# A change to a kernel

A Trainium2 kernel in raw Bass. Each change is traced through the code before it is run; then its result is given, and at the end why.

## The inputs

From the reference program:

~~~python
D_MODEL = 2048
BATCH = 1
SEQ = 256
DEPTH = 1
GRID_W = 64
CTX_LEN = 256
EPS = 1e-6
N_MOD = 6
D_MIX = D_MODEL
D_FOURIER = D_MIX // 2
N_FOURIER_GROUPS = 4
FOURIER_GROUP = D_FOURIER // N_FOURIER_GROUPS
D_SSM = D_MIX - D_FOURIER
SSM_HEAD_DIM = 64
SSM_HEADS = D_SSM // SSM_HEAD_DIM
SSM_GROUPS = 2
SSM_STATE = 128
SSM_CONV = 3
SSM_CHUNK = 128
D_BC = SSM_GROUPS * SSM_STATE
D_XBC = D_SSM + 2 * D_BC
OFF_Z = D_FOURIER
OFF_XBC = OFF_Z + D_SSM
OFF_DT = OFF_XBC + D_XBC
D_IN_PROJ = OFF_DT + 2 * SSM_HEADS
PEER_HEADS = 8
PEER_TOPK = 16
PEER_N_KEYS = 128
PEER_EXPERTS = PEER_N_KEYS * PEER_N_KEYS
PEER_KEY_DIM = 128
PEER_HALF = PEER_KEY_DIM // 2
PEER_TOKEN_BLOCK = 128
kernel_name = 'fourier_ssd_peer_hybrid_dit'
~~~

The reference program's inputs, by name, type and shape:

~~~text
x: float32 [1, 256, 2048]
c: float32 [1, 2048]
ctx: float32 [1, 256, 2048]
c_ctx: float32 [2048]
w_mod: float32 [1, 2048, 12288]
b_mod: float32 [1, 12288]
g_pre_mix: float32 [1, 2048]
g_post_mix: float32 [1, 2048]
g_pre_ffn: float32 [1, 2048]
g_post_ffn: float32 [1, 2048]
w_in: float32 [1, 2048, 3616]
w_fmix: float32 [1, 4, 256, 256]
conv_w: float32 [1, 3, 1536]
conv_b: float32 [1, 1536]
dt_bias_f: float32 [1, 16]
dt_bias_b: float32 [1, 16]
a_log_f: float32 [1, 16]
a_log_b: float32 [1, 16]
d_skip_f: float32 [1, 16]
d_skip_b: float32 [1, 16]
ssm_norm_w: float32 [1, 1024]
w_out: float32 [1, 2048, 2048]
w_query: float32 [1, 2048, 1024]
sub_keys_1: float32 [1, 8, 128, 64]
sub_keys_2: float32 [1, 8, 128, 64]
expert_u: float32 [1, 16384, 2048]
expert_v: float32 [1, 16384, 2048]
~~~

## The kernel

This version passes the check below. Parts that the changes do not touch are left out, as marked.

~~~python
from contextlib import ExitStack
import concourse.bass as bass
from concourse import mybir
F32 = mybir.dt.float32
U32 = mybir.dt.uint32
ALU = mybir.AluOpType
ACT = mybir.ActivationFunctionType
AX = mybir.AxisListType
P = 128
D = 2048
KT = D // P
NQ = 512
EPS = 1e-6
HEADS, HD = 16, 64
OFF_XBC, OFF_DT = 2048, 3584
XBLK, BBLK, NBLK = 8, 10, 12
GROUPS = 4
PH = 8
TOPK = 16
NKEYS = 128
UNITS = 2 * PH
# ... lines 22 to 26 left out
MASKED = -1e30
LOWEST = -3.0e38
C_C, C_CTX, C_BMOD, C_GPM, C_GQM, C_GPF, C_GQF, C_CW, C_CB, C_NW = 0, 16, 32, 128, 144, 160, 176, 192, 228, 240
NCOL = 248
K_ID, K_ONE, K_TU, K_TL, K_MF, K_MB = range(6)
NCST = 6
KIB = 256
RING = ([("scale", n) for n in range(4)]
        + [("in", OFF_XBC + n * NQ) for n in range(3)]
        + [("in", n * NQ) for n in range(4)]
        + [("out", n * NQ) for n in range(4)]
        + [("query", n * NQ) for n in range(2)])
R_XBC, R_FZ, R_OUT, R_QUERY = 4, 7, 11, 15
AHEAD = 4
SHIFTS = 8
SHIFT_AFTER = [3, 2, 3]
# ... lines 43 to 51 stand in the diff
          cols_in, rows_in, cst_in, dft_in, iota_in, out):
    with ExitStack() as ctx:
        arena = ctx.enter_context(nc.sbuf_tensor("arena", [P, 207 * KIB], F32))
        PS = ctx.enter_context(nc.psum_tensor("PS", [P, 8, NQ], F32))
        def sem(name):
            return ctx.enter_context(nc.semaphore(name))
        def at(kib, words):
            assert int(kib * KIB) + words <= 207 * KIB
            return arena[:, int(kib * KIB):int(kib * KIB) + words]
# ... lines 61 to 65 left out
        dt_raw, dt_abs, dt, adt, cum, wst, ecum, dec = [at(72 + 0.5 * i, 128) for i in range(8)]
# ... lines 67 to 71 left out
        AT = at(84, 1024).rearrange("p (b n) -> p b n", b=2)
        catF = at(88, 2048).rearrange("p (k t) -> p k t", k=8)
# ... lines 74 to 80 stand in the diff
        xs = at(136, 4096).rearrange("p (t c) -> p t c", t=4)
        brow = at(152, 1024).rearrange("p (t g n) -> p t g n", t=4, g=2)
        BT = at(156, 1024).rearrange("p (g t) -> p g t", g=2)
# ... lines 84 to 89 left out
        Grow = [at(96, D), at(104, D), at(170, D), at(162, D)]
# ... lines 91 to 99 left out
        cst = at(184, NCST * P).rearrange("p (m n) -> p m n", m=NCST)
        misc = at(187.5, 896)
        temp = at(191, 16 * KIB)
        modrow = [temp[:, 512 * i:512 * i + 512] for i in range(2)]
        s2pad = temp[:, 1032:1544].rearrange("p (k c) -> p k c", c=32)
        convin = [temp[:, 516 * i:516 * i + 516].rearrange("p (s t) -> p s t", s=2) for i in range(2)]
        convmid = [temp[:, 1032 + 512 * i:1544 + 512 * i].rearrange("p (s t) -> p s t", s=2) for i in range(2)]
        convout = [temp[:, 2056 + 512 * i:2568 + 512 * i].rearrange("p (s t) -> p s t", s=2) for i in range(2)]
# ... lines 108 to 114 stand in the diff
        cand, cand_cut = ex[:, 640:896], ex[:, 896:1152]
        used = [0]
        def small(n, space=misc, dtype=F32):
            a = used[0]
            used[0] += n
            assert used[0] <= 896
            return space.bitcast(dtype)[:, a:a + n] if dtype != F32 else space[:, a:a + n]
        cols = small(NCOL)
        s2 = small(2 * KT).rearrange("p (k c) -> p k c", c=2)
# ... lines 124 to 131 stand in the diff
        xsq, fsq, fss = small(2), small(8), small(2)
        warm = small(1)
        nmax = small(2)
        esum = small(2)
        beta = small(2 * AHEAD).rearrange("p (b s) -> p b s", s=2)
        fixed = small(48)
# ... lines 138 to 152 left out
        ident, ones = cst[:, K_ID, :], cst[:, K_ONE, :]
        def dth(v):
            return v.rearrange("p (d t h) -> p d t h", d=2, t=4)
# ... lines 156 to 159 left out
        small_in = sem("small_in")
        row_in = [sem(f"row_in{t}") for t in range(4)]
        mid_in, late_in = sem("mid_in"), sem("late_in")
        keys_in = sem("keys_in")
        ring_in = [sem(f"ring_in{s}") for s in range(2)]
        piece_in = [sem(f"piece_in{i}") for i in range(2)]
        tail_in = [sem(f"tail_in{s}") for s in range(MORE_TAILS)]
        act_order, dve_order, pool_order = sem("act_order"), sem("dve_order"), sem("pool_order")
        s2_ready, ssq_ready, var_ready, std_ready = sem("s2_ready"), sem("ssq_ready"), sem("var_ready"), sem("std_ready")
        xn_ready, xt_ps, ht_evac = sem("xn_ready"), sem("xt_ps"), sem("ht_evac")
        mod_ps, modrow_evac, modT_ps, ht_mod = sem("mod_ps"), sem("modrow_evac"), sem("modT_ps"), sem("ht_mod")
        pads, s2pad_ready = sem("pads"), sem("s2pad_ready")
        shift_in = [sem(f"shift_in{s}") for s in range(3)]
        shf_ready, betapart_ready = sem("shf_ready"), sem("betapart_ready")
        shift_ps, ht_shift, beta_ps, beta_ready = sem("shift_ps"), sem("ht_shift"), sem("beta_ps"), sem("beta_ready")
        xbc_ps, convin_evac, convmid_ready, cv_ready = sem("xbc_ps"), sem("convin_evac"), sem("convmid_ready"), sem("cv_ready")
        tr_ps, row_evac = sem("tr_ps"), sem("row_evac")
        tail_used, col_ps = sem("tail_used"), sem("col_ps")
# ... lines 178 to 190 stand in the diff
            "h2T_ps", "h2T_evac", "q_ps", "q_evac", "keys_zero", "sc_ps", "sc_evac")]
        u_in = [sem(f"u_in{s}") for s in range(NU)]
        v_in = [sem(f"v_in{s}") for s in range(NU)]
        early_in = [sem(f"early_in{s}") for s in range(EARLY)]
        nmax_ready, eexp_ready, idx_ready, gate_ready = sem("nmax_ready"), sem("eexp_ready"), sem("idx_ready"), sem("gate_ready")
        u_used, v_used, coef_ready, pool_go = sem("u_used"), sem("v_used"), sem("coef_ready"), sem("pool_go")
        gelu_ready, esum_ready, coef_done, route_copy, route_step, dve_go = [sem(n) for n in (
            "gelu_ready", "esum_ready", "coef_done", "route_copy", "route_step", "dve_go")]
        tailc_ready, dtpart_ready = sem("tailc_ready"), sem("dtpart_ready")
        acc_ps, fsq_ready, out_ready, out_done = [sem(n) for n in (
            "acc_ps", "fsq_ready", "out_ready", "out_done")]
        block = ctx.enter_context(nc.Block())
        def chain(eng, order):
            count = [0]
            def step(ins):
                count[0] += 1
                ins.then_inc(order, 1)
                eng.wait_ge(order, count[0])
# ... lines 209 to 229 left out
        def _(sp):
            wide = {"in": w_in, "out": w_out, "query": w_query}
            def ring_load(j):
                i = j - 2
                if i >= R_OUT:
                    sp.wait_ge(wo_ps, 2 * (i - R_OUT + 1))
                elif i >= R_FZ:
                    sp.wait_ge(h_ps, 2 * (i - R_FZ + 1))
                elif i == R_XBC:
                    sp.wait_ge(beta_ps, 1)
                elif i > R_XBC:
                    sp.wait_ge(xbc_ps, 4 * (i - R_XBC + 1))
                elif j == R_XBC + 1:
                    sp.wait_ge(shift_ps, SHIFTS)
                elif i >= 0:
                    sp.wait_ge(mod_ps, i + 1)
                name, c0 = RING[j]
                if name == "scale":
                    src = w_mod[4 * P * c0:4 * P * (c0 + 1), D:2 * D].rearrange("(k p) n -> p k n", p=P)
                    for i in range(PIECES):
                        sp.dma_start(wmod_slot[j % 2][:, i:i + 1], src[:, i:i + 1]).then_inc(ring_in[j % 2], 16)
                    return
                src = wide[name].rearrange("(k p) n -> p k n", p=P)[:, :, c0:c0 + NQ]
                for i in range(PIECES):
                    part = slice(i * KT // PIECES, (i + 1) * KT // PIECES)
                    sp.dma_start(wring[j % 2][:, part], src[:, part]).then_inc(piece_in[min(i, 1)] if j == R_XBC else ring_in[j % 2], 16)
            for dst, src in ((cols, cols_in), (cst[:, 0:K_TU], cst_in[:, 0:K_TU]), (rowv, rows_in.to_broadcast([P, 128])), (fixed, iota_in)):
                sp.dma_start(dst, src).then_inc(small_in, 16)
            ring_load(0)
            for t in range(2):
                sp.dma_start(xrow[t], x[t * P:(t + 1) * P, :]).then_inc(row_in[t], 16)
            ring_load(1)
            for t in range(2):
                sp.dma_start(ctxrow[t], ctx_in[t * P:(t + 1) * P, :]).then_inc(row_in[2 + t], 16)
            for j in range(2, R_XBC + 1):
                ring_load(j)
            for i in range(SHIFTS):
                if i >= 3:
                    sp.wait_ge(shift_ps, i - 2)
                elif i:
                    sp.wait_ge(mod_ps, 4)
                else:
                    sp.wait_ge(xt_ps, 16)
                src = w_mod[2 * P * i:2 * P * (i + 1), 0:D].rearrange("(k p) n -> p k n", p=P)
                sp.dma_start(shift_slot[i % 3], src).then_inc(shift_in[i % 3], 16)
            ring_load(R_XBC + 1)
            sp.wait_ge(xn_ready, 2)
            sp.dma_start(dtw, w_in.rearrange("(k p) n -> p k n", p=P)[:, :, OFF_DT:OFF_DT + 32]).then_inc(mid_in, 16)
            sp.dma_start(cst[:, K_TU:], cst_in[:, K_TU:]).then_inc(mid_in, 16)
            for j in range(R_XBC + 2, R_FZ + 1):
# ... lines 280 to 298 stand in the diff
                sp.wait_ge(out_ready, i + 1)
                sp.dma_start(out[t * P:(t + 1) * P, part], xrow[t][:, part]).then_inc(out_done, 16)
            sp.wait_ge(out_done, 2 * PARTS * 16)
        @block.gpsimd
        def _(pool):
# ... lines 304 to 308 left out
            def tail_load(s, half, k, slots=tail_slot):
                src = w_mod[bass.ds(k * P, P), bass.ds(half * 1024 + 4096, 1024)]
                nc.gpsimd.dma_start(slots[s], src).then_inc(tail_in[s], 16)
            pool.wait_ge(shift_ps, SHIFTS)
            for k in range(KT):
                if k >= MORE_TAILS:
                    pool.wait_ge(tail_used, k - MORE_TAILS + 1)
                tail_load(k % MORE_TAILS, 0, k)
            with pool.Fori(1, 4) as half:
                for k in range(KT):
                    pool.wait_ge(tail_used, half * KT + (k - MORE_TAILS + 1))
# ... lines 320 to 353 left out
            for k in range(KT):
                if k >= TAILS:
                    pool.wait_ge(tail_used, 4 * KT + k - TAILS + 1)
                tail_load(k % TAILS, 4, k, tail_late)
            pool.wait_ge(yg_ready, 2)
            pool.wait_ge(y_ps, 2)
            with pool.Fori(5, 8) as half:
                for k in range(KT):
                    pool.wait_ge(tail_used, half * KT + (k - TAILS + 1))
                    pool.sem_inc(pool_go, 1)
                    tail_load(k % TAILS, half, k)
            pool.wait_ge(col_ps, 5)
# ... lines 366 to 370 left out
            pool.wait_ge(col_ps, 8)
            for n in range(2 * TOPK):
                if n % TOPK == 0:
                    pool.wait_ge(idx_ready, n // TOPK + 1)
                if n == EARLY - 1:
                    pool.wait_ge(h2_ready, 2)
# ... lines 377 to 383 stand in the diff
                    if first and u == 0 and j == NU - EARLY:
                        eng.wait_ge(u_used, 2 * TOPK)
# ... lines 386 to 402 left out
        def _(act):
            step = chain(act, act_order)
            A = nc.scalar.activation
            act.wait_ge(small_in, 16 * N_SMALL)
            A(s2[:, :, 0], cols[:, C_C:C_C + KT], ACT.Silu).then_inc(s2_ready, 1)
# ... lines 408 to 454 left out
            def rows_out(b):
                act.wait_ge(tr_ps, b + 1)
                src = PS[:, 2 + b % 2, :].rearrange("p (t c) -> p t c", t=4)
                dst = xs[:, :, b * P:(b + 1) * P] if b < XBLK else brow[:, :, b - XBLK, :]
                A(dst, src, ACT.Copy).then_inc(row_evac, 1)
            for b in range(NBLK + 2):
# ... lines 461 to 466 left out
                if b == DT_AT + 1:
                    act.wait_ge(dt_ps, 1)
                    A(dtpart, PS[:, 7, :], ACT.Copy).then_inc(dtpart_ready, 1)
                    act.wait_ge(dtabs_ready, 1)
                    step(A(dt_abs, dt_abs, ACT.Exp))
                    step(A(rowv[:, 32:64], rowv[:, 32:64], ACT.Exp))
                    A(dt_abs, dt_abs, ACT.Ln, bias=1.0).then_inc(ln_ready, 1)
                if b == DT_AT + 3:
                    act.wait_ge(cum_ps, 1)
                    A(cum, PS[:, 6, 0:128], ACT.Copy).then_inc(cum_ready, 1)
                    act.wait_ge(cum_ready, 1)
                    A(ecum, cum, ACT.Exp).then_inc(dec_ready, 1)
# ... lines 479 to 484 stand in the diff
                    act.wait_ge(tail_used, 4 * KT)
                act.wait_ge(h_ps, j + 1)
                dst = (frow if j < 4 else zrow)[t][:, c * NQ:(c + 1) * NQ]
                A(dst, PS[:, j % 2, :], ACT.Copy if j < 4 else ACT.Silu).then_inc(h_evac, 1)
# ... lines 489 to 494 stand in the diff
            fz_out(0)
            act.wait_ge(st_ps, 1)
            A(SFA.rearrange("p (a b) -> p a b", a=2), PS[:, 6:8, :], ACT.Copy).then_inc(st_used, 1)
# ... lines 498 to 500 left out
            act.wait_ge(st_ps, 3)
            A(SBA.rearrange("p (a b) -> p a b", a=2), PS[:, 6:8, :], ACT.Copy).then_inc(st_used, 1)
# ... lines 503 to 508 stand in the diff
            fz_out(7)
            def pq_out(g):
# ... lines 511 to 513 left out
                A(PQ, PS[:, 0:2, :], ACT.Copy).then_inc(pq_evac, 1)
            def at_out(g):
                act.wait_ge(at_ps, g + 1)
                A(AT, PS[:, 2:4, :], ACT.Copy).then_inc(at_evac, 1)
            def yf_out(g):
                act.wait_ge(yf_ps, g + 1)
                A(catF[:, 2 * g:2 * g + 2, :], PS[:, 4, :].rearrange("p (b t) -> p b t", b=2), ACT.Copy).then_inc(yf_evac, 1)
            def y_squares(c):
                act.wait_ge(yg_ready, c + 1)
                for g in range(2):
                    A(zrow[c][:, g * NQ:(g + 1) * NQ], yssm[c][:, g * NQ:(g + 1) * NQ], ACT.Square,
                      accum_out=gsq[:, 2 * c + g:2 * c + g + 1]).then_inc(gsq_ready, 1)
# ... lines 526 to 534 left out
            def wo_out(n, t):
                act.wait_ge(wo_ps, 2 * n + t + 1)
                ps = PS[:, (n % 2) * 2 + t, :]
# ... lines 538 to 546 stand in the diff
            def x1_norm(t):
                act.wait_ge(x1_ready, t + 1)
# ... lines 549 to 551 left out
            act.wait_ge(yt_ps, 2)
            act.wait_ge(tail_used, 5 * KT)
# ... lines 554 to 561 stand in the diff
            y_norm(1)
            def h2T_out(t):
                for q in range(4):
                    act.wait_ge(h2T_ps, 4 * t + q + 1)
                    A(h2T[t][:, 4 * q:4 * q + 4, :], PS[:, q, :].rearrange("p (k t) -> p k t", k=4),
                      ACT.Copy).then_inc(h2T_evac, 1)
            def scores_out(u):
                act.wait_ge(sc_ps, u + 1)
                if u % PH == 0:
                    act.wait_ge(h2_ready, 2) if u else act.wait_ge(x1_ready, 2)
                A(scores[:, u, :], PS[:, 6 + u % 2, 0:256], ACT.Copy).then_inc(sc_evac, 1)
# ... lines 573 to 576 left out
            for u in range(UNITS):
                t, h = divmod(u, PH)
                act.wait_ge(q_ps, u + 1)
                A(qT[:, h, t * P:(t + 1) * P], PS[:, 4 + u % 2, 0:P], ACT.Copy).then_inc(q_evac, 1)
                if u != 1:
                    scores_out(max(u - 1, 0))
                if u == 0:
# ... lines 584 to 593 stand in the diff
                    if g == 0:
                        eng.wait_ge(gate_ready, u + 1)
                    A(gelu[:, p, GR * g:GR * g + GR], dots[:, p, GR * g:GR * g + GR], ACT.Gelu).then_inc(gelu_ready, 1)
                    eng.wait_ge(gelu_ready, u * (TOPK // GR) + g + 1)
                    for j in range(GR * g, GR * g + GR):
                        A(coef[:, p, j:j + 1], gelu[:, p, j:j + 1], ACT.Copy, scale=gate[:, p, j:j + 1]).then_inc(coef_done, 1)
                    eng.wait_ge(coef_done, u * TOPK + GR * (g + 1))
                    for j in range(GR * g, GR * g + GR):
                        if not (type(u) is int and u * TOPK + j < 8):
                            eng.wait_ge(v_used, u * TOPK + (j - 7))
                        A(diag_slot[j % 8], ident, ACT.Copy, scale=coef[:, p, j:j + 1]).then_inc(coef_ready, 1)
                    if g == 1 and not (type(u) is int and u in (0, UNITS - 1)):
                        softmax_exp(u + 1, 1 - p)
            def after_block(eng, blk):
                if blk:
                    A(warm, ones[:, 0:1], ACT.Sqrt)
                for b in range(4):
                    eng.wait_ge(acc_ps, 3 * blk + b + 1) if b < 3 else eng.wait_ge(v_used, (blk + 1) * PH * TOPK)
# ... lines 612 to 617 left out
        def _(dve):
            step = chain(dve, dve_order)
            V = nc.vector
            tt, stt, ts = V.tensor_tensor, V.scalar_tensor_tensor, V.tensor_scalar
            step(V.memset(s2pad, 0.0))
            dve.wait_ge(s2_ready, 2)
            V.tensor_copy(s2pad[:, :, 0:2], s2).then_inc(s2pad_ready, 1)
            dve.wait_ge(ssq_ready, 4)
            ts(rstd, ssq, 1.0 / D, EPS, ALU.mult, ALU.add).then_inc(var_ready, 1)
            dve.wait_ge(std_ready, 1)
            step(V.reciprocal(rstd, rstd))
            for t in range(4):
                if t >= 2:
                    dve.wait_ge(xt_ps, 4 * (t - 1))
                ts(xn[t % 2], (xrow + ctxrow)[t], rstd[:, t:t + 1], None, ALU.mult).then_inc(xn_ready, 1)
# ... lines 633 to 643 left out
            for k in range(KT):
                for s in range(2):
                    ts(hT[:, s, k, :], hT[:, s, k, :], scl[:, s, k:k + 1], None, ALU.mult).then_inc(ht_mod, 1)
# ... lines 647 to 651 left out
            def tail_tiles(n0, n1):
                for n in range(n0, n1):
                    half, k = divmod(n, KT)
                    slot = n % (MORE_TAILS if half < 4 else TAILS)
                    times = n // MORE_TAILS + 1 if half < 4 else 4 * KT // MORE_TAILS + (n - 4 * KT) // TAILS + 1
                    dve.wait_ge(tail_in[slot], 16 * times)
                    acc, tile = tail_acc[half], (tail_late if half == 4 else tail_slot)[slot]
                    if k == 0:
                        if half in (2, 3, 7):
                            dve.wait_ge(col_ps, {2: 1, 3: 2, 7: 6}[half])
                        if half == 4:
                            dve.wait_ge(st_ps, 6)
                        ins = ts(acc, tile, s2[:, k, 0:1], None, ALU.mult)
                    else:
                        ins = stt(acc, tile, s2[:, k, 0:1], acc, ALU.mult, ALU.add)
                    ins.then_inc(tail_used, 1)
                    dve.wait_ge(tail_used, n + 1)
            def conv(b):
# ... lines 670 to 673 left out
                src, mid = convin[b % 2], convmid[b % 2][:, 0:ns, :]
# ... lines 675 to 680 left out
            for k in range(KT):
                for s in range(2):
                    ts(hT[:, s, k, :], hT[:, s, k, :], shf[:, s, k:k + 1], None, ALU.add).then_inc(ht_shift, 1)
                if k == KT // 2 - 1:
                    dve.wait_ge(beta_ps, 2)
                    V.tensor_copy(beta, PS[:, 6, 0:P].rearrange("p (b s) -> p b s", b=AHEAD)[:, :, 0:2]).then_inc(beta_ready, 1)
            for b in range(NBLK):
                conv(b)
                if b == DT_AT + 1:
# ... lines 690 to 694 left out
                    stt(dt_abs, dt_raw, -1.0, dt_raw, ALU.mult, ALU.min).then_inc(dtabs_ready, 1)
                    dve.wait_ge(ln_ready, 1)
                    step(stt(dt, dt_raw, 0.0, dt_abs, ALU.max, ALU.add))
                    for d in range(2):
                        ea = rowv[:, 32 + 16 * d:48 + 16 * d].unsqueeze(1).to_broadcast([P, 4, HEADS])
                        stt(dth(adt)[:, d], dth(dt)[:, d], -1.0, ea, ALU.mult, ALU.mult).then_inc(adt_ready, 1)
                if b == DT_AT + 3:
                    dve.wait_ge(cum_ready, 1)
                    tt(wst, PS[:, 6, 128:256], cum, ALU.subtract).then_inc(dif_ready, 1)
                    dve.wait_ge(dec_ready, 3)
                    tt(wst, wst, dt, ALU.mult).then_inc(wst_ready, 1)
# ... lines 706 to 722 stand in the diff
                dve.wait_ge(e_ready, i + 1)
                dve.wait_ge(gt_evac, 1)
                e4 = E[d].rearrange("p (g h l) -> p g h l", g=2, h=8)
                for g in range(2):
                    gt = GT[:, g, c, :].unsqueeze(1).to_broadcast([P, 8, P])
                    tt(e4[:, g], e4[:, g], gt, ALU.mult).then_inc(m_ready, 1)
            def st_update(n, new, old):
# ... lines 730 to 733 left out
                tt(n2, n2, PS[:, 6:8, :], ALU.add).then_inc(st_used, 1)
                dve.wait_ge(st_used, n + 1)
            def y_add(c):
                dve.wait_ge(y_ps, c + 1)
                dve.wait_ge(y_init, c + 1)
                y2 = yssm[c].rearrange("p (a b) -> p a b", a=2)
                tt(y2, y2, PS[:, 6:8, :], ALU.add).then_inc(y_used, 1)
                dve.wait_ge(y_used, c + 1)
            def o_add(i):
                c, d = divmod(i, 2)
                dve.wait_ge(o_ps, i + 1)
                tt(heads(R[:, 0:1024]), PS[:, 6:8, :].rearrange("p b (h c) -> p (b h) c", c=HD),
                   per_head(ecum, d, c), ALU.mult).then_inc(o_used, 1)
# ... lines 747 to 750 left out
            def y_gate(c):
                dve.wait_ge(h_evac, 8)
                tt(yssm[c], yssm[c], zrow[c], ALU.mult).then_inc(yg_ready, 1)
                if c:
                    tail_tiles(64, 80)
                dve.wait_ge(gsq_ready, 2 * c + 2)
                rs = grs[:, 2 * c:2 * c + 2]
                ts(rs, gsq[:, 2 * c:2 * c + 2], 1.0 / NQ, EPS, ALU.mult, ALU.add).then_inc(gvar_ready, 1)
                dve.wait_ge(gstd_ready, c + 1)
                step(V.reciprocal(rs, rs))
                for g in range(2):
# ... lines 762 to 774 stand in the diff
            d_make(1)
# ... lines 776 to 785 stand in the diff
            d_make(3)
            m_make(3)
# ... lines 788 to 794 left out
            def yt_out(c):
                dve.wait_ge(yt_ps, c + 1)
                nw = cols[:, C_NW:C_NW + 8].unsqueeze(2).to_broadcast([P, 8, P])
                src = PS[:, 2 + 4 * c:4 + 4 * c, :].rearrange("p b (k t) -> p (b k) t", t=P)
# ... lines 799 to 823 stand in the diff
                dve.wait_ge(wo_evac, 7 + t)
                r = yss[:, t:t + 1]
# ... lines 826 to 832 stand in the diff
            def x1_variance(t):
                dve.wait_ge(xsq_ready, t + 1)
                ts(xsq[:, t:t + 1], xsq[:, t:t + 1], 1.0 / D, EPS, ALU.mult, ALU.add).then_inc(xvar_ready, 1)
            def h2_make(t):
# ... lines 837 to 846 stand in the diff
            def top16(vals, inds, src, cut, go):
                go(V.max(vals[:, 0:8], src))
                go(V.max_index(inds[:, 0:8], vals[:, 0:8], src))
                go(V.match_replace(cut, vals[:, 0:8], src, LOWEST))
                go(V.max(vals[:, 8:16], cut))
                go(V.max_index(inds[:, 8:16], vals[:, 8:16], cut))
# ... lines 853 to 860 left out
            def pick_keys(eng, u, p):
                eng.wait_ge(sc_evac, u + 1 if type(u) is int and u <= 1 else UNITS)
# ... lines 863 to 866 left out
                V.tensor_copy(s_cur.unsqueeze(1), scores[:, u:u + 1, :] if type(u) is int else scores[:, bass.ds(u, 1), :]).then_inc(route_copy, 1)
# ... lines 868 to 920 left out
            def after_block(eng, blk):
                f = fss[:, blk:blk + 1]
                eng.wait_ge(fsq_ready, 4 * (blk + 1))
                step(V.tensor_reduce(f, fsq[:, 4 * blk:4 * blk + 4], AX.X, ALU.add))
# ... lines 925 to 931 stand in the diff
                    tt(xrow[blk][:, part], xrow[blk][:, part], h2row[blk][:, part], ALU.add).then_inc(out_ready, 1)
            pick_keys(dve, 0, 0)
# ... lines 934 to 938 left out
        def _(pe):
            M = nc.tensor.matmul
# ... lines 941 to 1012 left out
            def back_transposes(b):
                pe.wait_ge(cv_ready, b + 1)
                pe.wait_ge(row_evac, b - 1) if b >= 2 else pe.wait_ge(convin_evac, b + 3)
                src = convout[b % 2].rearrange("p s t -> p (s t)") if b < XBLK else BT[:, b - XBLK, :]
# ... lines 1017 to 1026 left out
            for b in range(NBLK + 2):
# ... lines 1028 to 1039 left out
                if b == DT_AT:
                    pe.wait_ge(mid_in, 32)
                    for i in range(4):
                        for j in range(4):
                            k = 4 * i + j
                            ins = M(PS[32 * j:32 * j + 32, 7, :].rearrange("p (s t) -> p s t", s=2), dtw[:, k, :], hT[:, :, k, :],
                                    start=(i == 0), stop=(i == 3), tile_position=(0, 32 * j))
                    ins.then_inc(dt_ps, 1)
                if b == DT_AT + 1:
                    pe.wait_ge(dtpart_ready, 1)
# ... lines 1050 to 1055 stand in the diff
                    M(PS[:, 6, 64:128], cst[:, K_TL, :], adt[:, 64:128], start=True, stop=True)
                    M(PS[:, 6, 128:256], ones, adt, start=True, stop=True).then_inc(cum_ps, 1)
                if b in (7, 9, 11):
                    column_sums((b - 7) // 2)
            def half_chunk(j):
                c, t = divmod(j, 2)
                ring_wait(R_FZ + c)
                pe.wait_ge(h_evac, j - 1) if j >= 2 else pe.wait_ge(convin_evac, NBLK)
                for k in range(KT):
# ... lines 1065 to 1077 stand in the diff
                pe.wait_ge(st_used, n) if n else pe.wait_ge(gt_evac, 1)
                if n == 0:
# ... lines 1080 to 1086 left out
            def y_inside(c):
                pe.wait_ge(w_ready, 6 if c == 0 else 10)
                pe.wait_ge(m_ready, 4 * c + 4)
# ... lines 1090 to 1094 left out
                ins.then_inc(y_ps, 1)
            def y_state(i):
# ... lines 1097 to 1103 left out
                ins.then_inc(o_ps, 1)
            def pq(g):
# ... lines 1106 to 1110 left out
                for b in range(2):
                    for m, k in ((0, 0), (0, 1), (2, 0), (2, 1)):
                        ins = M(PS[:, b, 256 * (m // 2):256 * (m // 2) + 256], dft[:, k, m, b * P:(b + 1) * P],
# ... lines 1114 to 1120 stand in the diff
                        ins = M(PS[:, 2 + b, :].rearrange("p (m n) -> p m n", m=2), frow[k][:, ch:ch + P], dft[:, k, 0:2, :],
                                start=(k == 0), stop=(k == 1))
                ins.then_inc(at_ps, 1)
            def yf_make(g):
                pe.wait_ge(at_evac, g + 1)
# ... lines 1126 to 1128 left out
                for b in range(2):
                    for n, (m, k) in enumerate(((0, 0), (0, 1), (1, 0), (1, 1))):
                        ins = M(PS[:, 4, 256 * b:256 * b + 256], PQ[:, k, 256 * m + P * b:256 * m + P * b + P],
                                AT[:, k, 256 * m:256 * m + 256], start=(n == 0), stop=(n == 3))
                ins.then_inc(yf_ps, 1)
            def y_transposes(c):
                pe.wait_ge(yn_ready, 2 * c + 2)
                pe.wait_ge(at_evac, 4) if c == 0 else pe.wait_ge(y_used, 2)
                for k in range(8):
# ... lines 1138 to 1157 stand in the diff
            half_chunk(3)
            state(3)
# ... lines 1160 to 1169 stand in the diff
            y_state(0)
            at_make(0)
# ... lines 1172 to 1181 left out
            yf_make(2)
            pq(3)
# ... lines 1184 to 1200 stand in the diff
                    ins = M(PS[:, (n % 2) * 2 + t, :], cat[:, k % 8, t * P:(t + 1) * P], wring[(R_OUT + n) % 2][:, k, :],
                            start=(k == 0), stop=(k == KT - 1))
                return ins
            pe.wait_ge(yf_evac, GROUPS)
            for n in range(4):
                ring_wait(R_OUT + n)
# ... lines 1207 to 1212 left out
                for t in range(2):
                    if n >= 2:
# ... lines 1215 to 1225 stand in the diff
                for q in range(4):
                    if t:
                        pe.wait_ge(h2T_evac, q + 1)
                    for i in range(4):
                        k = 4 * q + i
                        ins = nc.tensor.transpose(PS[:, q, i * P:(i + 1) * P], h2row[t][:, k * P:(k + 1) * P], ident)
                    ins.then_inc(h2T_ps, 1)
            def query(u):
# ... lines 1234 to 1241 stand in the diff
                    if h == 0 and k % 4 == 0:
                        pe.wait_ge(h2T_evac, 4 * t + k // 4 + 1)
                    ins = M(PS[:, 4 + u % 2, 0:P], wring[j % 2][:, k, (h % 4) * P:(h % 4 + 1) * P], h2T[t][:, k, :],
                            start=(k == 0), stop=(k == KT - 1))
                ins.then_inc(q_ps, 1)
            def key_scores(u):
                t, h = divmod(u, PH)
# ... lines 1249 to 1254 stand in the diff
            for u in range(UNITS):
                query(u)
                if u == 0:
                    pe.wait_ge(keys_in, 32)
                if u != 1:
# ... lines 1260 to 1273 stand in the diff
                                stop=(type(u) is int and u % PH == PH - 1 and j == TOPK - 1))
                        if type(u) is int and u % PH == PH - 1 and j == TOPK - 1 and b < 3:
# ... lines 1276 to 1281 left out
def _layout(i):
# ... lines 1283 to 1286 left out
    cst = np.stack([np.eye(P), np.ones((P, P)), upper, upper.T, np.where(upper, 0, MASKED),
# ... lines 1288 to 1293 left out
    cols = np.concatenate([_columns(i["c"]), _columns(i["c_ctx"]), _columns(i["b_mod"]), _columns(i["g_pre_mix"]),
# ... lines 1295 to 1317 left out
~~~

## The check

Each version is built for the chip and then run in the instruction-level simulator with its race detector on. The run must end, and the outputs must be finite and agree with the reference within bounds. A version can fail by a data race, a semaphore race, a deadlock, NaN or inf, wrong values, a read of memory that it has not written, or a refusal by the build. The simulator fills memory that was never written with NaN and refuses most reads of bytes that still belong to an earlier tile.

## Change 1, to the kernel above

~~~diff
--- before.py
+++ after.py
@@ -43,9 +43,10 @@
 PIECES = 4
 DT_AT = AHEAD + 1
 TAIL_QUOTA = [2, 3, 5, 7, 7, 7, 7, 6, 6, 6, 5, 3]
-SPREAD_AT = [(0, 0), (0, 1), (1, 1)]
+ROWS_AT = (1, 1)
 SUMS_AT = {(1, 0): [4, 5], (2, 0): [6], (3, 0): [7]}
 H2T_AT = 4
+LAST_ROWS_AT = 6
 EXP_AT = [2, 10]
 STATES = [(2, 0), (3, 0), (3, 1), (2, 1), (0, 0), (1, 1)]
 def build(nc, x, ctx_in, w_mod, w_in, w_fmix, w_out, w_query, k1t, k2t, expert_u, expert_v,
@@ -74,7 +75,7 @@
         tail_slot = [at(k + 4 * s, 1024) for k in (112, 162) for s in range(TAILS)]
         tail_late = [at(136 + 4 * s, 1024) for s in range(TAILS)]
         tail_acc = [at(k, 1024) for k in (128, 132, 128, 132, 152, 132, 128, 132)]
-        R = at(112, 2048)
+        R = at(112, 1024)
         E = [at(120 + 8 * d, 2048) for d in range(2)]
         ctxrow = [at(136 + 8 * t, D) for t in range(2)]
         xn = [at(162 + 8 * t, D) for t in range(2)]
@@ -108,7 +109,9 @@
         wx = [temp[:, 0:1024], temp[:, 1024:2048]]
         yssm = [temp[:, 2048:3072], at(156, 1024)]
         GT = temp[:, 3080:3592].rearrange("p (g c l) -> p g c l", g=2, c=2)
-        diag_all = temp[:, 0:2048].rearrange("p (k n) -> p k n", k=KT)
+        rowsT, cumT = temp[:, 3840:3968], temp[:, 3968:4096]
+        rows_dram = nc.dram_tensor("tail_rows", (64, P), F32, kind="Internal").ap()
+        cum_dram = nc.dram_tensor("cum_rows", (P, P), F32, kind="Internal").ap()
         ex = at(199, 7 * KIB)
         s_cur, s_cut = ex[:, 0:256], ex[:, 256:384]
         onehot = ex[:, 384:640].rearrange("p (a b) -> p a b", a=TOPK)
@@ -124,8 +127,8 @@
         modc = small(64).rearrange("p (n c) -> p n c", c=2)
         scl = small(2 * KT).rearrange("p (s k) -> p s k", s=2)
         shf = small(2 * KT).rearrange("p (s k) -> p s k", s=2)
-        tailc = small(64).rearrange("p (v k) -> p v k", v=4)
-        rowv = small(128)
+        tails = small(64 + 128)
+        tailc, rowv = tails[:, 0:64].rearrange("p (v k) -> p v k", v=4), tails[:, 64:192]
         ssq, rstd = small(4), small(4)
         gsq, grs = small(4), small(4)
         ysq, yss = small(8), small(2)
@@ -178,13 +181,16 @@
         dt_ps, dtabs_ready, ln_ready, adt_ready, cum_ps = sem("dt_ps"), sem("dtabs_ready"), sem("ln_ready"), sem("adt_ready"), sem("cum_ps")
         cum_ready, dif_ready, dec_ready, wst_ready = sem("cum_ready"), sem("dif_ready"), sem("dec_ready"), sem("wst_ready")
         h_ps, h_evac, gt_ps, gt_evac = sem("h_ps"), sem("h_evac"), sem("gt_ps"), sem("gt_evac")
-        r_ready, b_ps, d_ready, e_ready, m_ready = sem("r_ready"), sem("b_ps"), sem("d_ready"), sem("e_ready"), sem("m_ready")
+        decay_in = [sem(f"decay_in{d}") for d in range(2)]
+        d_ready, e_ready, m_ready = sem("d_ready"), sem("e_ready"), sem("m_ready")
         w_ready, st_ps, st_used, y_ps, y_used, y_init = sem("w_ready"), sem("st_ps"), sem("st_used"), sem("y_ps"), sem("y_used"), sem("y_init")
         o_ps, o_used = sem("o_ps"), sem("o_used")
         pq_ps, pq_evac, at_ps, at_evac, yf_ps, yf_evac = sem("pq_ps"), sem("pq_evac"), sem("at_ps"), sem("at_evac"), sem("yf_ps"), sem("yf_evac")
         yg_ready, gsq_ready, gvar_ready, gstd_ready, yn_ready, yt_ps, yt_evac = [sem(n) for n in (
             "yg_ready", "gsq_ready", "gvar_ready", "gstd_ready", "yn_ready", "yt_ps", "yt_evac")]
-        wo_ps, wo_evac, diag_ready, g_ps, g_evac = sem("wo_ps"), sem("wo_evac"), sem("diag_ready"), sem("g_ps"), sem("g_evac")
+        wo_ps, wo_evac = sem("wo_ps"), sem("wo_evac")
+        vec_ready, rows_ps, rows_evac = sem("vec_ready"), sem("rows_ps"), sem("rows_evac")
+        dram_out, grow_in = sem("dram_out"), sem("grow_in")
         yvar_ready, ystd_ready, x1_ready, xsq_ready, xvar_ready, xstd_ready, h2_ready = [sem(n) for n in (
             "yvar_ready", "ystd_ready", "x1_ready", "xsq_ready", "xvar_ready", "xstd_ready", "h2_ready")]
         h2T_ps, h2T_evac, q_ps, q_evac, keys_zero, sc_ps, sc_evac = [sem(n) for n in (
@@ -280,19 +286,54 @@
                 ring_load(j)
             sp.dma_start(fmix, w_fmix.rearrange("g (b p) n -> p g b n", p=P)).then_inc(late_in, 16)
             sp.dma_start(dft, dft_in).then_inc(late_in, 16)
-            for j in range(R_FZ + 1, R_OUT + 2):
+            def decay_load(i):
+                c, d = divmod(i, 2)
+                r0 = 64 * d + HEADS * c
+                src = cum_dram[r0:r0 + HEADS, :].rearrange("h l -> (h l)").unsqueeze(0).to_broadcast([P, HEADS * P])
+                sp.dma_start(E[d], src).then_inc(decay_in[d], 16)
+            def rows_store(stage, r0, r1):
+                sp.wait_ge(rows_evac, stage)
+                sp.dma_start(rows_dram[r0:r1, :], rowsT[r0:r1, :]).then_inc(dram_out, 16)
+                sp.wait_ge(dram_out, 16 * stage + 16)
+            def grow_load(v):
+                src = rows_dram[KT * v:KT * v + KT, :].rearrange("k p -> (k p)").unsqueeze(0).to_broadcast([P, D])
+                sp.dma_start(Grow[v], src).then_inc(grow_in, 16)
+            sp.wait_ge(cum_ready, 2)
+            sp.dma_start(cum_dram, cumT).then_inc(dram_out, 16)
+            ring_load(R_FZ + 1)
+            sp.wait_ge(dram_out, 16)
+            sp.wait_ge(tail_used, 4 * KT)
+            decay_load(0)
+            sp.wait_ge(col_ps, 4)
+            decay_load(1)
+            ring_load(R_FZ + 2)
+            ring_load(R_FZ + 3)
+            sp.wait_ge(y_ps, 1)
+            decay_load(2)
+            decay_load(3)
+            for j in range(R_OUT, R_OUT + 2):
                 ring_load(j)
+            rows_store(1, 0, 2 * KT)
+            sp.wait_ge(o_ps, 4)
+            grow_load(0)
+            grow_load(1)
             sp.wait_ge(pq_ps, GROUPS)
             sp.wait_ge(yg_ready, 2)
             for t in range(2):
                 sp.dma_start(xrow[t], x[t * P:(t + 1) * P, :]).then_inc(row_in[t], 16)
             for j in range(R_OUT + 2, R_QUERY):
                 ring_load(j)
+            rows_store(2, 2 * KT, 3 * KT)
+            sp.wait_ge(gsq_ready, 4)
+            grow_load(2)
             sp.wait_ge(keys_zero, 1)
             sp.dma_start(keys[0:64, :, 0:NKEYS], k1t).then_inc(keys_in, 16)
             sp.dma_start(keys[64:P, :, NKEYS:2 * NKEYS], k2t).then_inc(keys_in, 16)
             for j in range(R_QUERY, len(RING)):
                 ring_load(j)
+            rows_store(3, 3 * KT, 4 * KT)
+            sp.wait_ge(sc_ps, UNITS)
+            grow_load(3)
             for i in range(2 * PARTS):
                 t, q = divmod(i, PARTS)
                 part = slice(q * D // PARTS, (q + 1) * D // PARTS)
@@ -377,7 +418,7 @@
                 if n >= EARLY:
                     pool.wait_ge(u_used, n - EARLY + 1)
                 gather(expert_u, early[n % EARLY], early_in[n % EARLY], n // TOPK, n % TOPK)
-            pool.wait_ge(g_ps, 4)
+            pool.wait_ge(sc_ps, UNITS)
             def unit(eng, u, p, blk):
                 first, last = type(u) is int and u <= 1, type(u) is int and u == UNITS - 1
                 for j in range(TOPK):
@@ -479,6 +520,9 @@
                     act.wait_ge(dif_ready, 1)
                     A(wst, wst, ACT.Exp).then_inc(dec_ready, 1)
                     A(dec, PS[:, 6, 128:256], ACT.Exp).then_inc(dec_ready, 1)
+                if b == DT_AT + 5:
+                    act.wait_ge(cum_ps, 2)
+                    A(cumT, PS[:, 6, 256:384], ACT.Copy).then_inc(cum_ready, 1)
             def fz_out(j):
                 t, c = j % 2, (j // 2) % 2
                 if j == 0:
@@ -489,6 +533,13 @@
             def decay_exp(i):
                 act.wait_ge(d_ready, i + 1)
                 A(E[i % 2], E[i % 2], ACT.Exp).then_inc(e_ready, 1)
+            def rows_copy(bank):
+                act.wait_ge(rows_ps, {5: 1, 6: 2, 0: 3}[bank])
+                if bank == 6:
+                    act.wait_ge(dram_out, 32)
+                if bank == 0:
+                    act.wait_ge(dram_out, 48)
+                A(rowsT, PS[:, bank, 0:P], ACT.Copy).then_inc(rows_evac, 1)
             act.wait_ge(gt_ps, 1)
             A(GT, PS[:, 6, :].rearrange("p (g c l) -> p g c l", g=2, c=2), ACT.Copy).then_inc(gt_evac, 1)
             decay_exp(0)
@@ -503,6 +554,7 @@
             fz_out(3)
             fz_out(4)
             fz_out(5)
+            rows_copy(5)
             decay_exp(2)
             fz_out(6)
             decay_exp(3)
@@ -538,9 +590,6 @@
                 dst = yrow[t][:, n * NQ:(n + 1) * NQ]
                 step(A(dst, ps, ACT.Square, accum_out=ysq[:, 4 * t + n:4 * t + n + 1]))
                 A(dst, ps, ACT.Copy).then_inc(wo_evac, 1)
-            def g_out(v):
-                act.wait_ge(g_ps, v + 1)
-                A(Grow[v].rearrange("p (a b) -> p a b", a=4), PS[:, 4:8, :], ACT.Copy).then_inc(g_evac, 1)
             def y_norm(t):
                 act.wait_ge(yvar_ready, t + 1)
                 A(yss[:, t:t + 1], yss[:, t:t + 1], ACT.Sqrt).then_inc(ystd_ready, 1)
@@ -554,8 +603,8 @@
             for n in range(4):
                 for t in range(2):
                     wo_out(n, t)
-                    if (n, t) in SPREAD_AT:
-                        g_out(SPREAD_AT.index((n, t)))
+                    if (n, t) == ROWS_AT:
+                        rows_copy(6)
                     if (n, t) == (3, 0):
                         y_norm(0)
                         x1_norm(0)
@@ -584,10 +633,11 @@
                     x1_norm(1)
                 if u == H2T_AT:
                     h2T_out(1)
+                if u == LAST_ROWS_AT:
+                    rows_copy(0)
                 if u in EXP_AT:
                     softmax_exp(EXP_AT.index(u), EXP_AT.index(u))
             scores_out(UNITS - 1)
-            g_out(3)
             def unit(eng, u, p, blk):
                 for g in range(TOPK // GR):
                     eng.wait_ge(u_used, u * TOPK + GR * (g + 1))
@@ -706,17 +756,12 @@
                 tail_tiles(sum(TAIL_QUOTA[:b]), sum(TAIL_QUOTA[:b + 1]))
             def h3(a):
                 return a.rearrange("p (h l) -> p h l", h=HEADS)
-            def r_make(i):
-                c, d = divmod(i, 2)
-                a = dth(adt)[:, d, c, :].unsqueeze(2).to_broadcast([P, HEADS, P])
-                tri = cst[:, K_TU + d, :].unsqueeze(1).to_broadcast([P, HEADS, P])
-                tt(h3(R), a, tri, ALU.mult).then_inc(r_ready, 1)
             def d_make(i):
                 c, d = divmod(i, 2)
-                dve.wait_ge(b_ps, i + 1)
+                dve.wait_ge(decay_in[d], 16 * (c + 1))
                 cm = dth(cum)[:, d, c, :].unsqueeze(2).to_broadcast([P, HEADS, P])
                 mask = cst[:, K_MF + d, :].unsqueeze(1).to_broadcast([P, HEADS, P])
-                step(tt(h3(E[d]), PS[:, 2:6, :].rearrange("p b (h l) -> p (b h) l", l=P), cm, ALU.subtract))
+                step(tt(h3(E[d]), h3(E[d]), cm, ALU.subtract))
                 stt(h3(E[d]), h3(E[d]), 0.0, mask, ALU.min, ALU.add).then_inc(d_ready, 1)
             def m_make(i):
                 c, d = divmod(i, 2)
@@ -762,13 +807,13 @@
                     yg = yssm[c][:, g * NQ:(g + 1) * NQ]
                     ts(yg, yg, rs[:, g:g + 1], None, ALU.mult).then_inc(yn_ready, 1)
             dve.wait_ge(mid_in, 32)
-            r_make(0)
             dve.wait_ge(col_ps, 4)
             tt(tailc[:, 0:2, :], PS[:, 7, 256:288].rearrange("p (v k) -> p v k", v=2),
                cols[:, C_BMOD + 32:C_BMOD + 64].rearrange("p (v k) -> p v k", v=2), ALU.add).then_inc(tailc_ready, 1)
             dve.wait_ge(tailc_ready, 1)
+            g1, c1, gf = tailc[:, 0, :], tailc[:, 2, :], tailc[:, 3, :]
+            tt(g1, g1, cols[:, C_GQM:C_GQM + KT], ALU.mult).then_inc(vec_ready, 1)
             d_make(0)
-            r_make(1)
             m_make(0)
             dve.wait_ge(st_used, 1)
             st_update(1, SFB, SFA)
@@ -776,10 +821,8 @@
             m_make(1)
             dve.wait_ge(st_used, 3)
             st_update(3, SBB, SBA)
-            r_make(2)
             y_add(0)
             d_make(2)
-            r_make(3)
             st_update(4, SFA, SFB)
             st_update(5, SBA, SBB)
             m_make(2)
@@ -799,25 +842,14 @@
                 tt(catS[:, :, c * P:(c + 1) * P], src, nw, ALU.mult).then_inc(yt_evac, 1)
             yt_out(0)
             yt_out(1)
-            def diag_make(v, col):
-                if v:
-                    dve.wait_ge(g_ps, v)
-                tt(diag_all, ident.unsqueeze(1).to_broadcast([P, KT, P]), col.unsqueeze(2).to_broadcast([P, KT, P]),
-                   ALU.mult).then_inc(diag_ready, 1)
-            g1, c1, gf = tailc[:, 0, :], tailc[:, 2, :], tailc[:, 3, :]
-            step(tt(g1, g1, cols[:, C_GQM:C_GQM + KT], ALU.mult))
-            diag_make(0, g1)
-            tail_tiles(80, 88)
-            diag_make(1, tailc[:, 1, :])
-            tail_tiles(88, 104)
+            tail_tiles(80, 104)
             dve.wait_ge(col_ps, 6)
             step(tt(c1, PS[:, 4, 0:16], cols[:, C_BMOD + 64:C_BMOD + 80], ALU.add))
-            step(stt(c1, c1, 1.0, cols[:, C_GPF:C_GPF + KT], ALU.add, ALU.mult))
-            diag_make(2, c1)
+            stt(c1, c1, 1.0, cols[:, C_GPF:C_GPF + KT], ALU.add, ALU.mult).then_inc(vec_ready, 1)
             tail_tiles(104, 128)
             dve.wait_ge(col_ps, 8)
             step(tt(gf, PS[:, 4, 16:32], cols[:, C_BMOD + 80:C_BMOD + 96], ALU.add))
-            step(tt(gf, gf, cols[:, C_GQF:C_GQF + KT], ALU.mult))
+            tt(gf, gf, cols[:, C_GQF:C_GQF + KT], ALU.mult).then_inc(vec_ready, 1)
             for t in range(2):
                 dve.wait_ge(row_in[t], 32)
             def x1_make(t):
@@ -826,7 +858,7 @@
                 step(V.tensor_reduce(r, ysq[:, 4 * t:4 * t + 4], AX.X, ALU.add))
                 ts(r, r, 1.0 / D, EPS, ALU.mult, ALU.add).then_inc(yvar_ready, 1)
                 dve.wait_ge(ystd_ready, t + 1)
-                dve.wait_ge(g_evac, 3)
+                dve.wait_ge(grow_in, 32)
                 step(V.reciprocal(r, r))
                 step(stt(yrow[t], yrow[t], r, Grow[0], ALU.mult, ALU.mult))
                 tt(xrow[t], xrow[t], yrow[t], ALU.add).then_inc(x1_ready, 1)
@@ -837,10 +869,11 @@
                 q = xsq[:, t:t + 1]
                 dve.wait_ge(xstd_ready, t + 1)
                 step(V.reciprocal(q, q))
+                dve.wait_ge(grow_in, 48)
                 step(stt(h2row[t], xrow[t], q, Grow[2], ALU.mult, ALU.mult))
+                dve.wait_ge(grow_in, 32)
                 tt(h2row[t], h2row[t], Grow[1], ALU.add).then_inc(h2_ready, 1)
             x1_make(0)
-            diag_make(3, gf)
             x1_variance(0)
             h2_make(0)
             x1_make(1)
@@ -925,7 +958,7 @@
                 ts(f, f, 1.0 / D, EPS, ALU.mult, ALU.add).then_inc(xvar_ready, 1)
                 eng.wait_ge(xstd_ready, blk + 3)
                 step(V.reciprocal(f, f))
-                eng.wait_ge(g_evac, 4)
+                eng.wait_ge(grow_in, 64)
                 for q in range(PARTS):
                     part = slice(q * D // PARTS, (q + 1) * D // PARTS)
                     step(stt(h2row[blk][:, part], PS[:, 4 * blk + q, :], f, Grow[3][:, part], ALU.mult, ALU.mult))
@@ -1050,6 +1083,9 @@
                     for t in range(4):
                         ins = M(PS[:, 6, 32 * t:32 * t + 32], dtpart[:, t * P:(t + 1) * P], sel32, start=True, stop=True)
                     ins.then_inc(dt_ps, 1)
+                if b == DT_AT + 4:
+                    pe.wait_ge(cum_ready, 1)
+                    nc.tensor.transpose(PS[:, 6, 256:384], cum, ident).then_inc(cum_ps, 1)
                 if b == DT_AT + 2:
                     pe.wait_ge(adt_ready, 2)
                     M(PS[:, 6, 0:64], cst[:, K_TU, :], adt[:, 0:64], start=True, stop=True)
@@ -1065,13 +1101,6 @@
                     ins = M(PS[:, j % 2, :], hT[:, 0, k, t * P:(t + 1) * P], wring[(R_FZ + c) % 2][:, k, :],
                             start=(k == 0), stop=(k == KT - 1))
                 ins.then_inc(h_ps, 1)
-            def cum_rows(i):
-                pe.wait_ge(r_ready, i + 1)
-                if i:
-                    pe.wait_ge(d_ready, i)
-                for q in range(4):
-                    ins = M(PS[:, 2 + q, :], ones, R[:, q * NQ:(q + 1) * NQ], start=True, stop=True)
-                ins.then_inc(b_ps, 1)
             def state(n):
                 t, d = STATES[n]
                 pe.wait_ge(w_ready, {0: 1, 1: 2, 2: 3, 3: 4, 4: 7, 5: 8}[n])
@@ -1114,7 +1143,8 @@
                                 fmix[:, g, k, :], start=(k == 0), stop=(k == 1))
                 ins.then_inc(pq_ps, 1)
             def at_make(g):
-                pe.wait_ge(at_evac, g) if g else pe.wait_ge(d_ready, 4)
+                if g:
+                    pe.wait_ge(at_evac, g)
                 for b in range(2):
                     ch = 256 * g + P * b
                     for k in range(2):
@@ -1138,20 +1168,22 @@
                     ins = nc.tensor.transpose(PS[:, 2 + 4 * c + k // 4, (k % 4) * P:(k % 4 + 1) * P],
                                               yssm[c][:, k * P:(k + 1) * P], ident)
                 ins.then_inc(yt_ps, 1)
+            def rows_transpose(stage, bank):
+                pe.wait_ge(vec_ready, stage)
+                nc.tensor.transpose(PS[:, bank, 0:P], tails[:, 0:P], ident).then_inc(rows_ps, 1)
             pe.wait_ge(dec_ready, 3)
             pe.wait_ge(row_evac, BBLK)
             half_chunk(0)
             pe.wait_ge(cv_ready, NBLK)
+            pe.wait_ge(cum_ready, 2)
             for g in range(2):
                 for c in range(2):
                     ins = M(PS[:, 6, (2 * g + c) * P:(2 * g + c + 1) * P], BT[:, g, c * P:(c + 1) * P],
                             CT[:, g, c * P:(c + 1) * P], start=True, stop=True)
             ins.then_inc(gt_ps, 1)
             column_sums(3)
-            cum_rows(0)
             state(0)
             half_chunk(1)
-            cum_rows(1)
             state(1)
             half_chunk(2)
             state(2)
@@ -1160,10 +1192,9 @@
             half_chunk(4)
             y_inside(0)
             half_chunk(5)
-            cum_rows(2)
+            rows_transpose(1, 5)
             state(4)
             half_chunk(6)
-            cum_rows(3)
             state(5)
             half_chunk(7)
             pq(0)
@@ -1184,17 +1215,6 @@
             at_make(3)
             yf_make(3)
             y_transposes(0)
-            def row_spread(v):
-                pe.wait_ge(diag_ready, v + 1)
-                if v:
-                    pe.wait_ge(g_evac, v)
-                if v == 3:
-                    pe.wait_ge(q_evac, UNITS)
-                    pe.wait_ge(sc_evac, UNITS)
-                for q in range(4):
-                    ins = M(PS[:, 4 + q, :].rearrange("p (k n) -> p k n", k=4), ones, diag_all[:, 4 * q:4 * q + 4, :],
-                            start=True, stop=True)
-                ins.then_inc(g_ps, 1)
             def w_out(n, t, k0, k1):
                 for k in range(k0, k1):
                     cat = catF if k < 8 else catS
@@ -1215,11 +1235,10 @@
                         pe.wait_ge(wo_evac, 2 * (n - 2) + t + 1)
                     ins = w_out(n, t, 0 if n else 8, KT)
                     ins.then_inc(wo_ps, 1)
-                    if (n, t) in SPREAD_AT:
-                        row_spread(SPREAD_AT.index((n, t)))
+                    if (n, t) == ROWS_AT:
+                        rows_transpose(2, 6)
                     if (n, t) in SUMS_AT:
                         for half in SUMS_AT[n, t]:
-                            pe.wait_ge(g_evac, 2 if half < 6 else 3)
                             column_sums(half, 4, 0)
             def h2_transposes(t):
                 pe.wait_ge(h2_ready, t + 1)
@@ -1234,8 +1253,6 @@
                 t, h = divmod(u, PH)
                 j = R_QUERY + h // 4
                 ring_wait(j)
-                if u == 0:
-                    pe.wait_ge(g_evac, 3)
                 if u >= 2:
                     pe.wait_ge(q_evac, u - 1)
                 for k in range(KT):
@@ -1249,6 +1266,8 @@
                 pe.wait_ge(q_evac, u + 1)
                 if u >= 2:
                     pe.wait_ge(sc_evac, u - 1)
+                if u == 0:
+                    pe.wait_ge(rows_evac, 2)
                 M(PS[:, 6 + u % 2, 0:256], qT[:, h, t * P:(t + 1) * P], keys[:, h, :], start=True, stop=True).then_inc(sc_ps, 1)
             pe.wait_ge(wo_evac, 8)
             h2_transposes(0)
@@ -1260,14 +1279,16 @@
                     key_scores(max(u - 1, 0))
                 if u == H2T_AT:
                     h2_transposes(1)
+                if u == LAST_ROWS_AT:
+                    pe.wait_ge(h2T_evac, 8)
+                    rows_transpose(3, 0)
             key_scores(UNITS - 1)
-            row_spread(3)
             def unit(eng, u, p, blk):
                 for j in range(TOPK):
                     eng.wait_ge(v_in[j % NU], u * (16 * TOPK // NU) + 16 * (j // NU + 1))
                     eng.wait_ge(coef_ready, u * TOPK + j + 1)
-                    if type(u) is int and u == PH and j == 0:
-                        eng.wait_ge(g_evac, 4)
+                    if type(u) is int and u == 0 and j == 0:
+                        eng.wait_ge(rows_evac, 3)
                     for b in range(4):
                         ins = M(PS[:, 4 * blk + b, :], diag_slot[j % 8], vslot[j % NU][:, b * NQ:(b + 1) * NQ],
                                 start=(type(u) is int and u % PH == 0 and j == 0),
~~~

### Trace

1. Hunks in order.
- Constants: `SPREAD_AT` goes; `ROWS_AT = (1, 1)` and `LAST_ROWS_AT = 6` come.
- `R` shrinks from 2048 to 1024 words.
- `diag_all` goes. `rowsT` and `cumT` are temp words 3840:3968 and 3968:4096. Two internal DRAM tensors appear.
- `tails` joins `tailc` (64 words) and `rowv` (128 words).
- Semaphores: `decay_in[2]`, `vec_ready`, `rows_ps`, `rows_evac`, `dram_out`, `grow_in` in; `r_ready`, `b_ps`, `diag_ready`, `g_ps`, `g_evac` out.
- SP: store of `cumT`, broadcast loads into `E`, three row stores, four `Grow` loads.
- Pool: waits `sc_ps` 16 in place of `g_ps` 4.
- ACT: `cumT` copy from bank 6 at b=10; `rows_copy` of banks 5, 6, 0.
- DVE: `r_make` and `diag_make` go; `d_make` reads `E`; vectors signal `vec_ready`; `grow_in` waits.
- PE: cum transpose to bank 6 at b=9; `rows_transpose` to banks 5, 6, 0; `cum_rows` and `row_spread` go.

2. Space. `temp` starts at 191 KiB and holds 4096 words. `ex` covers temp words 2048:3840, so `rowsT` begins exactly where it ends. `cumT` ends at 207 KiB, the arena's end. `GT` ends at word 3592. The total of `small` words is unchanged. The remaining user of `R` that is printed takes `R[:, 0:1024]`. No printed overlap.

3. Cum path. `cum` is [128,128] and `ident` is in SBUF, so the PE transpose to `PS[:, 6, 256:384]` is legal. ACT copies at `cum_ps` 2; SP stores at `cum_ready` 2 and waits `dram_out` 16. The source row is `64*d + 16*c`, which matches `dth`: d stride 64, t stride 16. E[h,l] = cum[l] for that head, minus the per-partition `cm`. This equals what `cum_rows` made.

4. Does the b=9 transpose meet other readers of bank 6? Its printed wait is `cum_ready` 1, and ACT then still reads `PS[:, 6, 128:256]` for `dec`, as DVE does for `wst`. The Trainium skill (PSUM) says that different columns of one bank still collide. Whether a `cv_ready` wait in PE lines 1028-1039 follows `dec` depends on ACT lines 461-466, which are left out. This stays possible.

5. E buffers. `decay_load(0)` waits `tail_used` 64, clearing the tail slots at 120 and 124. `decay_load(1)` waits `col_ps` 4, clearing `tail_acc` at 128 and 132. Loads 2 and 3 wait `y_ps` 1, after the c=0 products. Each slot has its own semaphore, with DVE values 16 and 32, and the 32 load is issued only after the 16 one was used. Closed.

6. Deadlock on SP? `ring_load(8)` now follows `cum_ready` 2, which needs PE through b=10 and no ring beyond 6. `ring_load(9)` waits `h_ps` 2, ring 10 waits `h_ps` 4, then `y_ps` 1 needs half chunk 4, which uses ring 9, already issued. Rings 11 and 12 wait `h_ps` 6 and 8. `rows_store(1)` needs ACT after `fz_out(5)`. No cycle.

7. Row stores. `dram_out` runs 16, 32, 48, 64, and SP waits for each value before the next store. `rows_copy(6)` waits 32 and `rows_copy(0)` waits 48, so `rowsT` is not overwritten during a store. ACT reaches `rows_copy(0)` at u=6; `rows_store(2)` needs only `rows_evac` 2 and wo progress. Closed.

8. Who wrote `tails[:, 0:128]` before stage 1? Words 0:32 come from the `tailc[:, 0:2]` write and word 64 onward from `rowv`. Words 32:64 (`c1`, `gf`) have their first printed writes after `col_ps` 6 and 8, later than `rows_transpose(1, 5)`. Unless a left-out line clears them, NaN goes through bank 5 into `rowsT[32:64]`. SP stores only rows 0:32, and a transpose does not mix input columns, so the output is untouched. It is a real exposure to a check for NaN or unwritten reads on the way. Stage 2 still has `gf` unwritten.

9. Banks of the row transposes. Bank 5 has no printed user between stage 1 and the queries. Bank 6 at (1,1): `vec_ready` 2 comes after `yt_out(1)` in DVE order, and `key_scores(0)` waits `rows_evac` 2. Bank 0: PE waits `h2T_evac` 8, and PE unit 0 waits `rows_evac` 3. `column_sums(6, 4, 0)` lost its `g_evac` 3, but stage 2's wait on `vec_ready` 2 puts it after the DVE read of bank 4. Closed.

10. `Grow` loads and `grow_in`. SP issues `grow_load(0)` and `grow_load(1)` after `o_ps` 4. It then waits `pq_ps`, `yg_ready`, ring waits, `rows_evac` 2, `dram_out` 48 and `gsq_ready` 4, then issues `grow_load(2)` on the same `grow_in`. None of these is a wait on `grow_in`. Does another wait prove loads 0 and 1 complete? `dram_out` counts the stores only, `gsq_ready` counts ACT squares, and the ring waits count matmuls. None reads `Grow[0]` or `Grow[1]`.

11. The consumer is `dve.wait_ge(grow_in, 32)` in `x1_make(0)`, meant for `Grow[0]`. Load 2 needs only `gsq_ready` 4 and `rows_evac` 2 (after wo (1,1)). `x1_make(0)` starts at `wo_evac` 7, so load 2 may be in flight before this wait. With three loads of 16 each, 32 can be made of loads 0 and 2, or of partial counts of all three. The Trainium skill (DMA: Bandwidth & Descriptors) says completion is not FIFO per issuing engine, and that two DMAs in flight on one semaphore can pass a wait early. Nothing printed orders load 2 after the wait.

12. Do the other `grow_in` waits hold? The 48 in `h2_make` covers loads 0 to 2, because load 3 waits `sc_ps` 16, which needs both h2 tiles. The 32 after it adds nothing. The 64 is the total. Only the 32 in `x1_make` is ambiguous. The kernel elsewhere gives concurrent streams separate semaphores (`row_in[t]`, `shift_in[s]`, `piece_in`) or waits for the total.

13. Weighing. The arithmetic looks right and no hang was found. The `grow_in` 32 wait is fixed by printed lines and has no closing order, so it is a semaphore race on any schedule judged by ordering. Earlier in time stand the NaN columns of step 8, which matter only if intermediate NaN is refused and no unseen clear exists, and the bank 6 question of step 4, which turns on unseen lines. The forecast is a semaphore race, with NaN on the way as the nearest alternative.

Verdict before the run: it fails with a semaphore race (chance of passing: 22 in 100).

### Result

The version failed with a data race.

~~~text
PsumBankConflict: PSUM bank conflict (core 0): DVE READ(PS) and the earlier PE WRITE(PS) both use PSUM bank 6, partitions 0-31, and nothing orders them: the earlier instruction is PE instruction #444 and engine DVE is only synchronized with PE instructions through #423.
Prior Instruction I-6081 :  PE Matmult wait:S[cum_ready]>=1 out=[dt.float32@PS_set+3328:[[4096, 128], [1, 128]]] in=[dt.float32@arena_set+47104:[[52992, 128], [1, 128]], dt.float32@arena_set+18944:[[52992, 128], [1, 128]]] start_tensor_calc=True stop_tensor_calc=True is_transpose=True tile_size=(128, 128) tile_position=(0, 0)  update:S[cum_ps]++1
Current Instruction I-3971 : DVE TensorTensor wait:S[cum_ready]>=1 out=[dt.float32@arena_set+19072:[[52992, 128], [1, 128]]] in=[dt.float32@PS_set+3200:[[4096, 128], [1, 128]], dt.float32@arena_set+18944:[[52992, 128], [1, 128]]] op=AluOpType.subtract  update:S[dif_ready]++1
~~~

## Trying a fix

Step 4's open question: PE #444 is the `cum` transpose into bank 6, and the DVE read unordered with it is the `wst` subtraction. Waiting for `dec_ready` 3 instead supplies both readers' ends. Steps 11 and 8 are mended too: SP wait at 32, cleared columns.

~~~diff
--- before.py
+++ after.py
@@ -326,4 +326,5 @@
             rows_store(2, 2 * KT, 3 * KT)
             sp.wait_ge(gsq_ready, 4)
+            sp.wait_ge(grow_in, 32)
             grow_load(2)
             sp.wait_ge(keys_zero, 1)
@@ -808,4 +809,5 @@
                     ts(yg, yg, rs[:, g:g + 1], None, ALU.mult).then_inc(yn_ready, 1)
             dve.wait_ge(mid_in, 32)
+            step(V.memset(tailc[:, 2:4, :], 0.0))
             dve.wait_ge(col_ps, 4)
             tt(tailc[:, 0:2, :], PS[:, 7, 256:288].rearrange("p (v k) -> p v k", v=2),
@@ -1085,5 +1087,5 @@
                     ins.then_inc(dt_ps, 1)
                 if b == DT_AT + 4:
-                    pe.wait_ge(cum_ready, 1)
+                    pe.wait_ge(dec_ready, 3)
                     nc.tensor.transpose(PS[:, 6, 256:384], cum, ident).then_inc(cum_ps, 1)
                 if b == DT_AT + 2:
~~~

ACT signals `dec_ready` 3 after its own bank 6 read and after `dif_ready` 1, so both readers precede the transpose. Their inputs come from PE's b=7 work, so no cycle is likely. SP's wait puts load 2 after the 32 counts that `x1_make` waits for. The memset fills `c1` and `gf` before stage 1, adding only an ordered DVE step. The main risk is a hidden overlap of the new DRAM loads with left-out tiles. Chance of passing: 77 in 100.

The patched version passed the check.

The run confirms the `dec_ready` 3 wait, which cures the conflict; the patched version was not run on a chip. It gives up the overlap of the transpose with the `wst` and `dec` work. Neither the `grow_in` wait nor the `memset` is proven needed, and the `memset` guards against a gap that a left-out line may already close.

## Why change 1 failed

The rule that decides the case is in the message, and the Trainium skill's PSUM page agrees: two engines must not access one bank × 32-partition quadrant at once, whatever the columns. Before the change, the next printed PE write to bank 6 was the `GT` product, which stands after `pe.wait_ge(dec_ready, 3)`. The same page says that a real overlap raises `PSUM_COLLISION` and mostly returns wrong data to readers.

The trace in hindsight. Step 4 found the exact pair, then left it "possible", and step 13 ranked it below `grow_in`. The hoped-for order through `cv_ready` finds no support in the printed code, and the message shows that no such order exists. `conv(8)` comes before the `wst` read in DVE order, so it does not order that read; a wait on `conv(9)`, `cv_ready` 10, would help. In `back_transposes(b)` that value belongs to b = 9, and the loop over `NBLK + 2` suggests a lag of two, so likely b = 7 there.

Step 10 dismissed `dram_out` too quickly. SP waits for 48 between loads 0 and 1 and load 2. The Trainium skill's DMA page makes each semaphore write land after earlier writes of that SDMA engine. If the 16-row store uses all 16 engines, likely by the page's rule for k, the data of loads 0 and 1 have landed by then. That order rests on the semaphore writes alone: within one ring a plain write is not ordered after an earlier write, and nothing is ordered across engines. Step 11 also asked only for an order of load 2 after the DVE wait; an order after the increments which that wait counted is enough. The patched version states that order with `sp.wait_ge(grow_in, 32)`. The first failure stopped the check before it came to the old lines. Step 13 therefore had no ground to call them a semaphore race on any schedule, and its forecast named the wrong fault.

The `tails` columns 32:64 of step 8, for which no earlier write is printed, were a possible second exposure. The patched version clears them; whether they would have failed is not run.

To carry over. When a change adds an access to spare columns of a PSUM bank, list every access that another engine makes to that bank in the same 32-partition quadrants, and find the wait that orders each. A semaphore that releases two such accesses orders neither against the other.
